# A change to a kernel

A Trainium2 kernel in Tile. Each change is traced through the code before it is run; then its result is given, and at the end why.

## The inputs

From the reference program:

~~~python
D_MODEL = 1024
BATCH = 1
SEQ = 2048
DEPTH = 1
ATT_HEADS = 8
ATT_KV_HEADS = 2
ATT_HEAD_DIM = 128
ATT_GROUP = ATT_HEADS // ATT_KV_HEADS
ROPE_THETA = 500000.0
ROPE_FRACTION = 4
IDX_HEADS = 4
IDX_DIM = 64
TOPK_MAX = 256
Q_BLOCK = 128
SSM_EXPAND = 2
SSM_D_INNER = SSM_EXPAND * D_MODEL
SSM_HEAD_DIM = 64
SSM_HEADS = SSM_D_INNER // SSM_HEAD_DIM
SSM_GROUPS = 4
SSM_STATE = 128
SSM_CONV = 4
SSM_CHUNK = 128
N_BRANCHES = 2
EPS = 1e-6
ATT_Q_DIM = ATT_HEADS * ATT_HEAD_DIM
ATT_KV_DIM = ATT_KV_HEADS * ATT_HEAD_DIM
ATT_ROT_DIM = ATT_HEAD_DIM // ROPE_FRACTION
IDX_ROT_DIM = IDX_DIM // ROPE_FRACTION
SSM_CONV_DIM = SSM_D_INNER + 2 * SSM_GROUPS * SSM_STATE
IN_SPLITS = (ATT_Q_DIM, ATT_KV_DIM, ATT_KV_DIM, ATT_Q_DIM, IDX_HEADS * IDX_DIM, IDX_DIM, IDX_HEADS,
             SSM_D_INNER, SSM_CONV_DIM, SSM_HEADS, N_BRANCHES * D_MODEL)
IN_DIM = sum(IN_SPLITS)
kernel_name = "hybrid_dsa_mamba2_gated_block"
_drawn_inputs = setup_inputs
def setup_inputs(seed: int = 0) -> dict:
    key = jax.random.key(seed)
    ks = jax.random.split(key, 24)
    nrm = jax.random.normal
    f32 = jnp.float32
    dt0 = jnp.exp(jax.random.uniform(ks[14], (DEPTH, SSM_HEADS), dtype=f32)
                  * (np.log(0.1) - np.log(0.001)) + np.log(0.001))
    return {
        "x": nrm(ks[0], (BATCH, SEQ, D_MODEL), f32),
        "c": nrm(ks[1], (BATCH, D_MODEL), f32),
        "positions": jnp.broadcast_to(jnp.arange(SEQ, dtype=jnp.int32)[None, :], (BATCH, SEQ)),
        "ada_w": nrm(ks[2], (DEPTH, D_MODEL, 3 * D_MODEL), f32) * (0.5 * D_MODEL ** -0.5),
        "ada_b": nrm(ks[3], (DEPTH, 3 * D_MODEL), f32) * 0.01,
        "norm_g": 1.0 + 0.1 * nrm(ks[4], (DEPTH, D_MODEL), f32),
        "w_in": nrm(ks[5], (DEPTH, D_MODEL, IN_DIM), f32) * D_MODEL ** -0.5,
        "q_norm_g": 1.0 + 0.1 * nrm(ks[6], (DEPTH, ATT_HEAD_DIM), f32),
        "k_norm_g": 1.0 + 0.1 * nrm(ks[7], (DEPTH, ATT_HEAD_DIM), f32),
        "idx_k_ln_g": 1.0 + 0.1 * nrm(ks[8], (DEPTH, IDX_DIM), f32),
        "idx_k_ln_b": 0.01 * nrm(ks[9], (DEPTH, IDX_DIM), f32),
        "conv_w": nrm(ks[10], (DEPTH, SSM_CONV, SSM_CONV_DIM), f32) * SSM_CONV ** -0.5,
        "conv_b": 0.01 * nrm(ks[11], (DEPTH, SSM_CONV_DIM), f32),
        "dt_bias": dt0 + jnp.log(-jnp.expm1(-dt0)),
        "a_log": jnp.log(jax.random.uniform(ks[12], (DEPTH, SSM_HEADS), f32, 1.0, 16.0)),
        "d_skip": 1.0 + 0.1 * nrm(ks[13], (DEPTH, SSM_HEADS), f32),
        "ssm_norm_g": 1.0 + 0.1 * nrm(ks[15], (DEPTH, SSM_D_INNER), f32),
        "w_branch_att": nrm(ks[16], (DEPTH, ATT_Q_DIM, D_MODEL), f32) * ATT_Q_DIM ** -0.5,
        "w_branch_ssm": nrm(ks[17], (DEPTH, SSM_D_INNER, D_MODEL), f32) * SSM_D_INNER ** -0.5,
        "w_out": nrm(ks[18], (DEPTH, D_MODEL, D_MODEL), f32) * D_MODEL ** -0.5,
    }
def setup_inputs(seed=0):
    import zlib
    import numpy as np
    out = dict(_drawn_inputs(seed))
    spreads = {}
    factors = {'ada_b': 8.0,
     'q_norm_g': 8.0,
     'k_norm_g': 8.0,
     'idx_k_ln_g': 8.0,
     'idx_k_ln_b': 42.59,
     'conv_b': 8.0,
     'd_skip': 5.792,
     'ssm_norm_g': 3.251}
    for name, (base, spread) in spreads.items():
        noise = np.random.default_rng([zlib.crc32(name.encode()), seed]).standard_normal(out[name].shape)
        drawn = base * np.exp(spread * noise) if base else spread * noise
        out[name] = jnp.asarray(drawn.astype(out[name].dtype))
    for name, factor in factors.items():
        out[name] = (out[name] * factor).astype(out[name].dtype)
    return out
~~~

## The kernel

This version passes the check below. Parts that the changes do not touch are left out, as marked.

~~~python
import math
from contextlib import ExitStack
import numpy as _np
import concourse.bass as bass
import concourse.tile as tile
from concourse import mybir
import concourse._compat as _compat
def _warn_once_fixed(msg, *args, **kwargs):
    pass
_compat.warn_once_per_call_stack = _warn_once_fixed
_compat.log.warn_once_per_call_stack = _warn_once_fixed
try:
    bass.log.warn_once_per_call_stack = _warn_once_fixed
except Exception:
    pass
F32 = mybir.dt.float32
F32R = mybir.dt.float32r
BF16 = mybir.dt.bfloat16
I32 = mybir.dt.int32
U8 = mybir.dt.uint8
I8 = mybir.dt.int8
AF = mybir.ActivationFunctionType
OP = mybir.AluOpType
AX = mybir.AxisListType
PSUM = bass.MemoryType.PSUM
DRAM = bass.MemoryType.DRAM
P = 128
D = 1024
KC = D // P
HD = 128
NH = 8
ROPE_HALF = 16
IH = 4
ID = 64
IDX_HALF = 8
SH = 32
SG = 4
SP = 64
EPS = 1e-6
THETA = 500000.0
BIG = 1e30
LOWEST = -3.0e38
C_Q, C_K, C_V, C_ZA = 0, 1024, 1280, 1536
C_QI, C_DT, C_G = 2560, 8004, 8036
C_ZS, C_X, C_B, C_C = 2884, 4932, 6980, 7492
def inv_freq(rot):
    return _np.power(_np.float32(THETA), -(_np.arange(0, rot, 2, dtype=_np.float32) / _np.float32(rot))).astype(_np.float32)
RATE_B = 0.4
BG_PS = dict(tr=2, bg=4)
MM_PS = dict(mm=2)
SC_T = "bg"
Q_T = "tr"
RB_T = "tr"
OUT_T = ("bg", "bg")
ATT_PS = dict(ao=1, tx=1)
TURNS = ["tr", "tr", "tx"]
RA = 1.1
ORDER = lambda n: list(range(n))
LAG = 0
ADA = 7
PK = (4.0, 4.0)
PQ = (3.8, 3.8)
PX = (2.8, 2.8)
PZ = (4.0, 4.0)
PA = (4.0, 4.0)
PG = (4.0, 3.6)
PT = 1.0
SCY = 8.0
RSX = "gpsimd"
RSI = "vector"
RSK = "vector"
RSQ = "vector"
RSS = ("vector", "vector")
PB = 0
ASB = (7, 7)
YR = ("vector", "gpsimd")
ECB = ("vector", "gpsimd")
XTB = 2
TB = (2, 2, 3)
SSDC = (3.5, 2, 2)
OUTN = (1, 1, 1, 1)
YT = 1
SEB = 2
SYB = 5
RBD = 2
ZR = "gpsimd"
XB = 2
WE = "vector"
HD_V = (8, 8)
HD_P = (0, 0)
TURN = 2
WB = 8
RAW = 3
class Layer:
    def __init__(self, ctx, tc, a, out):
        self.ctx, self.tc, self.nc, self.a, self.out = ctx, tc, tc.nc, a, out
        self.S = a["x"].shape[1]
        self.HT = self.S // 2
        self.NT = self.S // P
        self.topk = min(256, self.S // 4)
        self.dram = ctx.enter_context(tc.tile_pool(name="scratch", bufs=1, space=DRAM))
        self.const = ctx.enter_context(tc.tile_pool(name="const", bufs=1))
        self.bg, self.credit, self.done, self.ps = [], 0.0, set(), {}
        self.later = 0
    def pump(self, us):
        self.credit = min(self.credit + us * self.scale, 40.0)
        main = self.tc.cur_priority
        self.tc.cur_priority = max(self.later, main + LAG)
        while self.credit > 0 and self.bg:
            try:
                r = next(self.bg[0])
                if r == 0:
                    break
                self.credit -= r
            except StopIteration:
                self.bg.pop(0)
        self.later = self.tc.cur_priority
        self.tc.cur_priority = main
    def drain(self, key=None):
        while self.bg and (key is None or key not in self.done):
            try:
                if next(self.bg[0]) == 0:
                    raise RuntimeError("background work waits for what never comes")
            except StopIteration:
                self.bg.pop(0)
    def banks(self, ctx, name, side="left", **bufs):
        pool = ctx.enter_context(self.tc.tile_pool(name=name, bufs=1, space=PSUM, side=side))
        for tag, n in bufs.items():
            self.ps[tag] = (pool, n)
    def bank(self, tag):
        pool, n = self.ps[tag]
        return pool.tile([P, 512], F32, name=tag, tag=tag, bufs=n)
    def mm3(self, ps, sh, sl, mh, ml, start, stop):
        t = self.nc.tensor
        t.matmul(ps, sh, mh, start=start, stop=False)
        t.matmul(ps, sl, mh, start=False, stop=False)
        t.matmul(ps, sh, ml, start=False, stop=stop)
    def rsqrt(self, pool, v, n, eng, eps=EPS, scale=1.0):
        nc = self.nc
        w = pool.tile([P, n], F32, name="rs_w", tag="rs_w", bufs=2)
        i = pool.tile([P, n], I32, name="rs_i", tag="rs_i", bufs=2)
        y = pool.tile([P, n], F32, name="rs_y", tag="rs_y", bufs=3)
        s = pool.tile([P, n], F32, name="rs_s", tag="rs_s", bufs=2)
        e = getattr(nc, eng)
        e.tensor_scalar(w, v, scale, eps, op0=OP.mult, op1=OP.add)
# ... lines 146 to 157 left out
    def consts(self):
        nc, a, c = self.nc, self.a, self.const
        self.ident = c.tile([P, P], F32, name="ident")
        nc.gpsimd.memset(self.ident, 0.0)
        nc.gpsimd.affine_select(self.ident, self.ident, pattern=[[-1, P]], compare_op=OP.not_equal,
                                fill=1.0, base=0, channel_multiplier=1)
        with self.tc.tile_pool(name="cvec", bufs=1) as cp:
            v = cp.tile([KC, P], F32, name="cv")
            nc.scalar.dma_start(v, a["c"].rearrange("b (k p) -> (b k) p", p=P))
            pt = self.bank("mm")
            nc.tensor.transpose(pt[:, 0:KC], v, self.ident[0:KC, 0:KC])
            self.sc = c.tile([P, KC], F32, name="sc")
            nc.scalar.activation(self.sc, pt[:, 0:KC], AF.Silu)
        self.ones = c.tile([P, P], F32, name="ones")
        nc.gpsimd.memset(self.ones, 1.0)
        self.tri = c.tile([P, P], F32, name="tri")
        nc.gpsimd.memset(self.tri, 1.0)
        nc.gpsimd.affine_select(self.tri, self.tri, pattern=[[1, P]], compare_op=OP.is_ge,
                                fill=0.0, base=0, channel_multiplier=-1)
        self.keep = c.tile([P, P], F32, name="keep")
        nc.gpsimd.memset(self.keep, 3.3e38)
        nc.gpsimd.affine_select(self.keep, self.keep, pattern=[[-1, P]], compare_op=OP.is_ge,
                                fill=LOWEST, base=0, channel_multiplier=1)
        self.cm = c.tile([P, 2 * P], BF16, name="cm")
        nc.gpsimd.memset(self.cm, 0.0)
        nc.gpsimd.affine_select(self.cm[:, P:], self.cm[:, P:], pattern=[[-1, P]], compare_op=OP.is_ge,
                                fill=-BIG, base=0, channel_multiplier=1)
    def small_vectors(self):
        nc, a, c = self.nc, self.a, self.const
        tmp = ExitStack()
        cp = tmp.enter_context(self.tc.tile_pool(name="cols", bufs=1))
        va = cp.tile([P, P], F32, name="va")
        vb = cp.tile([P, P], F32, name="vb")
# ... lines 191 to 201 left out
        self.ca = c.tile([P, P], F32, name="ca")
        self.cb = c.tile([P, P], F32, name="cb")
# ... lines 204 to 206 left out
        def bcast(name, ap, n):
            t = c.tile([P, n], F32, name=name)
            nc.scalar.dma_start(t, ap.to_broadcast([P, n]))
            return t
# ... lines 211 to 217 left out
    def rope_tables(self):
        nc, c, NT = self.nc, self.const, self.NT
        nf = ROPE_HALF + IDX_HALF
        room = self.hpool.tile([P, KC * 512], F32R, name="h_hi", tag="h_hi", bufs=self.HT // 512)
        at = [0]
        def part(n, dt=F32):
            at[0] += n
            return room.bitcast(dt)[:, at[0] - n:at[0]]
        def table(dt=F32):
            return part(NT * nf, dt).rearrange("p (t f) -> p t f", t=NT)
# ... lines 228 to 243 left out
        self.cos = c.tile([P, NT, nf], F32, name="cos")
        self.sin = c.tile([P, NT, nf], F32, name="sin")
# ... lines 246 to 261 left out
    def mod_cols(self, pool, part, bufs, bank):
        nc = self.nc
        acc = pool.tile([P, D], F32, name="adacc", tag="adacc", bufs=1 + (bufs > 4))
        ps = self.bank(bank)
        for k in range(KC):
            w = pool.tile([P, D], F32, name="adaw", tag=f"adaw{k == KC - 1}", bufs=bufs if k < KC - 1 else 1 + (bufs > 4))
# ... lines 268 to 272 left out
        for v, col, o in ((acc, self.ones[:, 0:1], 0), (w, self.sc[:, KC - 1:KC], KC)):
# ... lines 274 to 276 left out
    def modulation(self, pool, x):
        nc, c = self.nc, self.const
        self.shift = c.tile([P, KC], F32, name="shift")
        self.amp = c.tile([P, KC], F32, name="amp")
# ... lines 281 to 285 left out
        b1 = pool.tile([P, KC], F32, name="b1")
# ... lines 287 to 291 left out
    def mod_gate(self, pool):
        nc, p = self.nc, pool
        p1, p2 = self.mod_cols(pool, 2, 3, "bg")
        g = p.tile([P, P], F32, name="gcol")
        nc.vector.memset(g, 0.0)
        nc.vector.tensor_tensor(g[:, 0:KC], p1, self.gb, op=OP.add)
        nc.vector.tensor_tensor(g[:, 0:KC], p2, g[:, 0:KC], op=OP.add)
        pt = self.bank("tr")
        nc.tensor.transpose(pt[:, 0:P], g, self.ident)
        nc.vector.tensor_copy(g[0:KC], pt[0:KC, 0:P])
        nc.sync.dma_start(self.gate_d.rearrange("b (k p) -> (b k) p", p=P), g[0:KC])
    def x_pair(self, row, on_act=False):
        nc, p = self.nc, self.xpool
        x = p.tile([P, 2, D], F32, name="x", bufs=2)
        nc.sync.dma_start(x, self.a["x"][0, row:row + 2 * P, :].rearrange("(t p) d -> p t d", p=P))
        ss = p.tile([P, 2], F32, name="ss", bufs=2)
        for t in range(2):
            junk = p.tile([P, 512], F32, name="h", bufs=3)
# ... lines 310 to 317 left out
    def h_steps(self, h, x, half, tags, keep):
# ... lines 319 to 321 left out
        for k in range(0, KC, 2):
# ... lines 323 to 327 left out
            e = p.tile([P, 512], F32, name="h", bufs=3).rearrange("p (j l) -> p j l", j=2)
# ... lines 329 to 336 left out
    def h_new(self):
        sbs = self.HT // 512
        return tuple(self.hpool.tile([P, KC, 512], F32R, name=n, tag=n, bufs=sbs) for n in ("h_hi", "h_lo"))
    def h_gen(self, s, row, tags, keep=None, on_act=False):
        x = [self.x_pair(row, on_act)]
        yield
        x.append(self.x_pair(row + 256))
        h = self.h_new()
        for half in range(2):
            yield from self.h_steps(h, x[half], half, tags, keep)
        self.h[s] = h
    def h_again(self, s, src):
        nc = self.nc
        hi, lo = h = self.h_new()
        raw = lo.bitcast(F32)
        for k in range(0, KC, 2):
            nc.sync.dma_start(raw[:, k:k + 2], src[:, k:k + 2])
        yield
        for k in range(KC):
            nc.scalar.copy(hi[:, k], raw[:, k])
            nc.vector.tensor_tensor(lo[:, k], raw[:, k], hi[:, k].bitcast(F32), op=OP.subtract)
            yield
        self.h[s] = h
    def split_w(self, raw, cols=512, pool=None):
        nc, p = self.nc, pool or self.wpool
        hi = p.tile([P, 512], F32R, name="w_hi", tag="w_hi", bufs=self.wb)
        lo = p.tile([P, 512], F32R, name="w_lo", tag="w_lo", bufs=self.wb)
        nc.scalar.copy(hi[:, :cols], raw[:, :cols])
        self.w_eng.tensor_tensor(lo[:, :cols], raw[:, :cols], hi[:, :cols].bitcast(F32), op=OP.subtract)
        return hi, lo
    def w_tok(self, segs, pool=None):
        cols = sum(n for _, n in segs)
        res = []
        for k in range(KC):
            raw = self.wpool.tile([P, 512], F32, name="w_raw", tag="w_raw", bufs=RAW)
            o = 0
            for c0, n in segs:
                self.nc.sync.dma_start(raw[:, o:o + n], self.a["w_in"][0, k * P:(k + 1) * P, c0:c0 + n])
                o += n
            hi, lo = self.split_w(raw, cols, pool)
            res.append((hi[:, :cols], lo[:, :cols]))
        return res
    def w_strip(self, c0):
        res = []
        w = self.a["w_in"][0].rearrange("(k p) c -> p k c", p=P)
        for j in range(2):
            raw = self.wpool.tile([P, 512], F32, name="w_raw", tag="w_raw", bufs=RAW)
            self.nc.sync.dma_start(raw.rearrange("p (k c) -> p k c", k=4), w[:, 4 * j:4 * j + 4, c0:c0 + P])
            hi, lo = self.split_w(raw)
            for k in range(4):
                res.append((hi[:, k * P:(k + 1) * P], lo[:, k * P:(k + 1) * P]))
        return res
    def proj_tok(self, w, t):
        cols = w[0][0].shape[1]
        ps = self.bank("mm")
        hi, lo = self.h[t // 4]
        s = slice((t % 4) * P, (t % 4 + 1) * P)
        for k in range(KC):
            self.mm3(ps[:, :cols], hi[:, k, s], lo[:, k, s], w[k][0], w[k][1], k == 0, k == KC - 1)
        return ps
    def proj_strip(self, w, s):
        ps = self.bank("mm")
        hi, lo = self.h[s]
        for k in range(KC):
            self.mm3(ps, w[k][0], w[k][1], hi[:, k], lo[:, k], k == 0, k == KC - 1)
        return ps
    def rope(self, pool, x1, x2, t0, nt, half, heads):
# ... lines 404 to 408 left out
        t1, t2 = (pool.tile([P, nt * heads * half], F32, name=n, tag=n, bufs=1).rearrange(
# ... lines 410 to 416 left out
    def indexer_inputs(self, hf, w, g, beside):
        nc, p = self.nc, self.work
        nt = self.HT // P
        if hf not in self.dt:
            self.dt[hf] = self.const.tile([P, nt, SH], F32, name=f"dt{hf}")
        if True:
            t0 = hf * nt + 4 * g
            e = p.tile([P, 4, 324], F32, name="ie", bufs=1)
# ... lines 425 to 435 left out
            qd = self.dram.tile([4 * P, 256], F32, name=f"qi{hf}_{g}")
# ... lines 437 to 439 left out
            kd = p.tile([P, 4, 2, ID], F32, name="kd", bufs=1)
            k = kd[:, :, 0]
            mu = p.tile([P, 4], F32, name="mu", bufs=2)
            var = p.tile([P, 4], F32, name="var", bufs=2)
# ... lines 444 to 460 left out
            h = p.tile([P, 512], F32R, name="kih", bufs=1)
# ... lines 462 to 464 left out
    def pieces(self, n):
        res, o = [], 0
        while n - o > 0:
            m = min(512, n - o)
            if 0 < n - o - m < 256:
                m = n - o - 256 if n - o >= 512 else m
            res.append((o, m))
            o += m
        return res
    def index_scores(self, b, sc):
        nc, p = self.nc, self.spool
        n = (b + 1) * P
        q = p.tile([P, IH, 2, ID], F32, name="iq", bufs=1)
# ... lines 478 to 483 left out
        qh = p.tile([P, 512], F32R, name="iqh", bufs=1)
        ql = p.tile([P, 512], F32R, name="iql", bufs=1)
        nc.scalar.copy(qh, ps)
        nc.vector.tensor_tensor(ql, ps, qh.bitcast(F32), op=OP.subtract)
        for o, m in self.pieces(n):
            for h in range(IH):
# ... lines 490 to 493 left out
                r = p.tile([P, 512], F32, name="relu", bufs=2)
# ... lines 495 to 503 left out
    def scores_of(self, blocks, tag):
        buf = self.spool.tile([P, 2048], F32, name="score" + tag, bufs=1)
        sc, o = [], 0
        for b in blocks:
            sc.append(buf[:, o:o + (b + 1) * P])
            o += (b + 1) * P
            yield from self.index_scores(b, sc[-1])
        return sc
    def small(self, n, dt, name):
        return self.spool.tile([P, n], dt, name=name, bufs=2)
    def count(self, sc, thr, op, cnt):
        for i, x in enumerate(sc):
            n = x.shape[1]
            junk = self.spool.tile([P, 2048], U8, name="junk", bufs=1)
            t = thr if isinstance(thr, float) else thr[:, i:i + 1]
            self.nc.vector.tensor_scalar(junk[:, :n], x, t, 0.0, op0=op, op1=OP.add, accum_out=cnt[:, i:i + 1])
# ... lines 520 to 533 left out
    def search_sign(self, sc):
# ... lines 535 to 540 left out
        def signs(thr):
            for i, x in enumerate(sc):
                n = x.shape[1]
                junk = self.spool.tile([P, 2048], I8, name="sjunk", bufs=1)
                nc.scalar.activation(junk[:, :n], x, AF.Sign, scale=-1.0, bias=thr[:, i:i + 1],
                                     accum_out=sg[:, i:i + 1])
# ... lines 547 to 581 left out
    def choose(self, blocks, sc, T):
# ... lines 583 to 589 left out
        for i, b in enumerate(blocks):
            prev = None
            t1 = tf[:, i:i + 1]
            for o in range(0, (b + 1) * P, 512):
                m = min(512, (b + 1) * P - o)
                s = sc[i][:, o:o + m]
                eq = p.tile([P, 512], F32, name="eq", bufs=1)[:, :m]
                pre = p.tile([P, 512], F32, name="pre", bufs=2)[:, :m]
                self.done.add(f"mask{b}" if o + m == (b + 1) * P else None)
                sel = p.tile([P, 512], BF16, name="sel", bufs=2)[:, :m]
# ... lines 600 to 607 left out
    def select(self, bd, ba):
        sd = yield from self.scores_of(bd, "d")
        sa = yield from self.scores_of(ba, "a")
        runs = [self.search_exact(sd)]
        cost = sum(x.shape[1] for x in sd) * 1.05e-3 + 0.14 * len(sd) + 0.3
        if ba:
            runs.append(self.search_sign(sa))
            cost += 0.3
        T = [None, None]
        live = [0, 1][:len(runs)]
        while live:
            for r in list(live):
                try:
                    next(runs[r])
                except StopIteration as e:
                    T[r] = e.value
                    live.remove(r)
            yield cost
        yield from self.choose(bd, sd, T[0])
        if ba:
            yield from self.choose(ba, sa, T[1])
    def qk_norm(self, src, t0, nt, heads, g):
        nc, p = self.nc, self.work
        ss = p.tile([P, nt * heads], F32, name="qss", tag="qss", bufs=2)
        xh = src.rearrange("p t (h d) -> p t h d", d=HD)
        for t in range(nt):
            for h in range(heads):
                junk = p.tile([P, HD], BF16, name="qjunk", tag="qjunk", bufs=1)
# ... lines 636 to 642 left out
    def kv(self, hf, w, tiles, beside=iter(())):
        nc, p = self.nc, self.work
        nt = self.HT // P
        for t in tiles:
            t0 = hf * nt + t
            ke = p.tile([P, 2, 256], F32, name="ke", bufs=1)
            vh = p.tile([P, 2, 256], F32R, name="vh", bufs=1)
            vl = p.tile([P, 2, 256], F32R, name="vl", bufs=1)
# ... lines 651 to 660 left out
            for h in range(2):
# ... lines 662 to 664 left out
                kh = p.tile([P, 256], F32R, name="kh", bufs=1)
                kl = p.tile([P, 256], F32R, name="kl", bufs=1)
# ... lines 667 to 671 left out
    def queries(self, hf):
        nc, p = self.nc, self.work
        nt = self.HT // P
        for c in range(2):
            w = self.w_tok([(C_Q + 512 * c, 512)])
            for t in range(0, nt, 2):
                qe = p.tile([P, 2, 512], F32, name="qe", bufs=2)
# ... lines 679 to 685 left out
    def z_ssm(self, hf):
        nc, p = self.nc, self.work
        nt = self.HT // P
        for c in range(4):
            w = self.w_tok([(C_ZS + 512 * c, 512)])
            for t in range(nt):
                ps = self.proj_tok(w, t)
                e = p.tile([P, 512], F32, name="ev", tag="ev", bufs=2)
                nc.scalar.activation(e, ps, AF.Silu)
                nc.scalar.dma_start(self.zs[hf][t * P:(t + 1) * P, c * 512:(c + 1) * 512], e)
                self.pump(PZ[hf])
    def strip_jobs(self, hf, kind):
        if kind == "xbc":
            return [(C_X + j * P, self.xbc_unit, (hf, j)) for j in range(24)]
        if kind == "z":
            return [(C_ZA + j * P, self.plain_unit, (j, AF.Silu, self.za[hf], PA[hf])) for j in range(8)]
        return [(C_G + j * P, self.plain_unit, (j, AF.Copy, self.gt[hf], PG[hf])) for j in range(16)]
    def strips(self, jobs):
        for c0, unit, args in jobs:
            w = self.w_strip(c0)
            for s in range(self.HT // 512):
                unit(self.proj_strip(w, s), s, *args)
    def strip_block(self, jobs, ws, s, beside=iter(())):
        for (_, unit, args), w in zip(jobs, ws):
            unit(self.proj_strip(w, s), s, *args)
            for _ in range(-(-10 // len(jobs))):
                next(beside, None)
        for _ in beside:
            pass
    def plain_unit(self, ps, s, j, func, dst, us):
        nc, p = self.nc, self.work
        e = p.tile([P, 512], F32, name="ev", tag="ev", bufs=2)
        nc.scalar.activation(e, ps, func)
        nc.scalar.dma_start(dst[j * P:(j + 1) * P, s * 512:(s + 1) * 512], e)
        self.pump(us)
    def xbc_unit(self, ps, s, hf, j):
        nc, p = self.nc, self.work
        sbs = self.HT // 512
        xr = p.tile([P, 515], F32, name="xr", bufs=2)
# ... lines 725 to 732 left out
        y = p.tile([P, 512], F32, name="cv", bufs=2)
# ... lines 734 to 742 left out
        if j < 20:
# ... lines 744 to 746 left out
            e = p.tile([P, 512], F32, name="ev", tag="ev", bufs=2)
# ... lines 748 to 752 left out
    def ssd_scalars(self, hf):
# ... lines 754 to 756 left out
        with self.tc.tile_pool(name=f"dts{hf}", bufs=1, side="right") as p:
            x = self.dt[hf].rearrange("p t h -> p (t h)")
            u = p.tile([P, m], F32, name="u")
            z = p.tile([P, m], F32, name="z")
            z2 = p.tile([P, m], F32, name="z2")
# ... lines 762 to 776 left out
            adt = p.tile([P, nt, SH], F32, name="adt")
            nc.vector.tensor_tensor(adt, self.dt[hf], self.neg_a[:, None, :].to_broadcast([P, nt, SH]), op=OP.mult)
            adt = adt.rearrange("p t h -> p (t h)")
            ps = self.bank("bg")
            nc.tensor.matmul(ps[:, :m], self.tri, adt, start=True, stop=True)
            sv = (p if hf else c).tile([P, 4, m], F32, name="sv", tag="sv", bufs=1)
            acf, ea, cd, ddf = (sv[:, i] for i in range(4))
            nc.vector.tensor_copy(acf, ps[:, :m])
            ps = self.bank("bg")
            nc.tensor.matmul(ps[:, :m], self.ones, adt, start=True, stop=True)
            nc.scalar.activation(ea, acf, AF.Exp)
            nc.scalar.activation(cd, ps[:, :m], AF.Exp)
            nc.vector.tensor_tensor(ddf, ps[:, :m], acf, op=OP.subtract)
            nc.vector.tensor_scalar(ddf, ddf, 0.0, None, op0=OP.min)
            nc.scalar.activation(ddf, ddf, AF.Exp)
            if hf:
                nc.sync.dma_start(self.sv_d, sv)
            else:
                self.sv[0] = sv
            for o in range(0, m, P):
                pt = self.bank("tr")
                nc.tensor.transpose(pt[:, :P], acf[:, o:o + P], self.ident)
                e = p.tile([P, P], F32, name="ae", bufs=2)
                nc.vector.tensor_copy(e, pt[:, :P])
                nc.sync.dma_start(self.acT[hf][o:o + P], e)
    def ssd_chunk(self, hf, c):
        first = hf == 0 and c == 0
        last = hf == 1 and c == self.HT // P - 1
        ss = self.ssd_pool.tile([P, SG], F32, name="sss", bufs=2)
        ys = []
        for g in range(SG):
            u = self.ssd_group(hf, c, g, first, last, ss[:, g:g + 1])
            next(u)
            yield SSDC[0]
            yield from self.ssd_rest()
            self.live = (u, hf, c, ss, ys)
    def ssd_rest(self):
        if self.live:
            u, hf, c, ss, ys = self.live
            self.live = None
            next(u)
            yield SSDC[1]
            ys.append(next(u))
            yield SSDC[2]
            if self.outs:
                self.ssd_out(*self.outs.pop(0))
            if len(ys) == SG:
                r = self.rsqrt(self.ssd_pool, ss, SG, RSS[self.attending], scale=1.0 / 512)
                self.outs += [(hf, c, g, ys[g], r[:, g:g + 1]) for g in range(SG)]
                yield 0.6
    def ssd_flush(self):
        yield from self.ssd_rest()
        while self.outs:
            self.ssd_out(*self.outs.pop(0))
            yield 0.6
    def ssd_group(self, hf, c, g, first, last, ss):
        nc, p = self.nc, self.ssd_pool
        ac, ea, cd, ds = (self.sv[hf][:, i].rearrange("p (t h) -> p t h", h=SH) for i in range(4))
        idle = nc.gpsimd if self.attending else nc.vector
        tk = slice(c * P, (c + 1) * P)
        hs = slice(8 * g, 8 * g + 8)
        gs = slice(g * P, (g + 1) * P)
        b3 = [P, 8, SP]
        def spread(v):
            return v[:, :, None].to_broadcast(b3)
        def heads(v):
            return v.rearrange("p (h d) -> p h d", h=8)
        e = p.tile([P, 8, P], F32, name="se", bufs=SEB)
        r0 = c * SH + 8 * g
        nc.sync.dma_start(e, self.acT[hf][r0:r0 + 8].rearrange("h l -> (h l)")[None, :].to_broadcast([P, 8 * P]).rearrange(
            "p (h l) -> p h l", h=8))
        bT, cT, bt = (p.tile([P, P], F32, name=n, bufs=2) for n in ("bT", "cT", "bt"))
        nc.sync.dma_start(bT, self.bT[hf][gs, tk])
        nc.sync.dma_start(cT, self.cT[hf][gs, tk])
        nc.sync.dma_start(bt, self.bt[hf][tk, gs])
        x = p.tile([P, 512], F32, name="sx", bufs=XB)
        z = p.tile([P, 512], F32, name="sz", bufs=2)
        nc.sync.dma_start(x, self.xs[hf][tk, g * 512:(g + 1) * 512])
        nc.sync.dma_start(z, self.zs[hf][tk, g * 512:(g + 1) * 512])
        ch, cl, bh, bl = (p.tile([P, P], F32R, name=n, bufs=2) for n in ("ch", "cl", "bh", "bl"))
        for s, h, l in ((cT, ch, cl), (bt, bh, bl)):
            nc.scalar.copy(h, s)
            nc.gpsimd.tensor_tensor(l, s, h.bitcast(F32), op=OP.subtract)
        dv = HD_V[self.attending]
        k = dv + HD_P[self.attending]
        for h in range(8):
            col = ac[:, c, 8 * g + h:8 * g + h + 1]
            if h < k:
                (nc.vector if h < dv else nc.gpsimd).tensor_scalar(e[:, h], e[:, h], col, 0.0, op0=OP.subtract, op1=OP.min)
            else:
                nc.scalar.activation(e[:, h], e[:, h], AF.Relu, bias=col, scale=-1.0)
        if k:
            nc.scalar.activation(e[:, :k], e[:, :k], AF.Exp)
        if k < 8:
            nc.scalar.activation(e[:, k:], e[:, k:], AF.Exp, scale=-1.0)
        ps = self.bank("bg")
        nc.tensor.matmul(ps[:, :P], bT, cT, start=True, stop=True)
        cbm = p.tile([P, P], F32, name="cbm", bufs=2)
        nc.vector.tensor_tensor(cbm, ps[:, :P], self.tri, op=OP.mult)
        getattr(nc, ECB[self.attending]).tensor_tensor(e, e, cbm[:, None, :].to_broadcast([P, 8, P]), op=OP.mult)
        xt = p.tile([P, 512], F32, name="sxt", bufs=XTB)
        nc.gpsimd.tensor_tensor(heads(xt), heads(x), spread(self.dt[hf][:, c, hs]), op=OP.mult)
        nc.gpsimd.tensor_tensor(heads(x), heads(x), spread(self.dsk[:, hs]), op=OP.mult)
        yield
        st = self.state[:, g]
        y = p.tile([P, 512], F32, name="sy", bufs=SYB)
        if not first:
            sh = p.tile([P, 512], F32R, name="sth", tag="shi", bufs=2)
            sl = p.tile([P, 512], F32R, name="stl", tag="slo", bufs=2)
            nc.scalar.copy(sh, st)
            nc.gpsimd.tensor_tensor(sl, st, sh.bitcast(F32), op=OP.subtract)
            yo = self.bank("bg")
            self.mm3(yo, ch, cl, sh, sl, True, True)
            nc.vector.tensor_tensor(heads(y), heads(yo), spread(ea[:, c, hs]), op=OP.mult)
        yd = self.bank("bg")
        for h in range(8):
# ... lines 893 to 897 left out
        if not last:
            xw = p.tile([P, 512], F32, name="sxw", bufs=1)
            xh = p.tile([P, 512], F32R, name="sxh", tag="shi", bufs=2)
            xl = p.tile([P, 512], F32R, name="sxl", tag="slo", bufs=2)
# ... lines 902 to 911 left out
        idle.tensor_tensor(y, y, z, op=OP.mult)
        nc.scalar.activation(z, y, AF.Square, accum_out=ss)
        yield y
    def ssd_out(self, hf, c, g, y, r):
        nc, p = self.nc, self.ssd_pool
        tk = slice(c * P, (c + 1) * P)
        getattr(nc, YR[self.attending]).tensor_scalar(y, y, r, None, op0=OP.mult)
        pt = self.bank(OUT_T[self.attending])
        for k in range(4):
            nc.tensor.transpose(pt[:, k * P:(k + 1) * P], y[:, k * P:(k + 1) * P], self.ident)
        yt = p.tile([P, 512], F32, name="yt", bufs=YT)
        nc.scalar.copy(yt, pt)
        nc.scalar.dma_start(self.yT[hf][g * 512:(g + 1) * 512, tk].rearrange("(k c) l -> c k l", c=P),
                            yt.rearrange("p (k l) -> p k l", k=4))
    def load_kv(self, kv, g, hf):
        nc, HT, nt = self.nc, self.HT, self.HT // P
        p = self.apool
        for n, src in (("kT_hi", self.k_hi), ("kT_lo", self.k_lo)):
            t = p.tile([P, HT], F32R, name=f"{n}{hf}")
            nc.sync.dma_start(t.bitcast(F32), src[hf][g])
            kv[n, hf] = t
        for n, src in (("vt_hi", self.v_hi), ("vt_lo", self.v_lo)):
            t = p.tile([P, nt, HD], F32R, name=f"{n}{hf}")
            nc.sync.dma_start(t.bitcast(F32), src[hf][:, g * HD:(g + 1) * HD].rearrange("(t p) c -> p t c", p=P))
            kv[n, hf] = t
    def key_pieces(self, n):
        HT = self.HT
        res = [(0, o, o, m) for o, m in self.pieces(min(n, HT))]
        if n > HT:
            res += [(1, o, HT + o, m) for o, m in self.pieces(n - HT)]
        return res
    def att_prep(self, g, b, kv):
        nc, p = self.nc, self.apool
        nt = self.HT // P
        hf, t = divmod(b, nt)
        n = (b + 1) * P
        tk = slice(t * P, (t + 1) * P)
        q = p.tile([P, 512], F32, name="aq", bufs=2)
# ... lines 950 to 952 left out
        else:
            mask = p.tile([P, self.S], BF16, name="am", bufs=2)[:, :n]
# ... lines 955 to 958 left out
        qh = p.tile([P, 512], F32R, name="qh", bufs=2)
        ql = p.tile([P, 512], F32R, name="ql", bufs=2)
        nc.scalar.copy(qh, pt)
        nc.vector.tensor_tensor(ql, pt, qh.bitcast(F32), op=OP.subtract)
        z = p.tile([P, 512], F32, name="az", bufs=2)
        nc.sync.dma_start(z.rearrange("p (h l) -> p h l", h=4),
                          self.za[hf][g * 512:(g + 1) * 512, tk].rearrange("(h d) l -> d h l", d=HD))
        sums = p.tile([P, 8], F32, name="asum", bufs=2)
        return dict(g=g, b=b, kv=kv, hf=hf, n=n, tk=tk, mask=mask, qh=qh, ql=ql, z=z, sums=sums, pr=[])
    def att_scores(self, u):
        nc, p = self.nc, self.apool
        n, kv = u["n"], u["kv"]
        HT = self.HT
        pcs = self.key_pieces(n)
        parts = [(0, min(n, HT))] + ([(HT, n - HT)] if n > HT else [])
        for i in range(4):
            s = [p.tile([P, HT], F32, name=f"as{t}", tag=f"as{t}", bufs=ASB[t])[:, :m]
                 for t, (_, m) in zip((0, 1) if len(parts) > 1 else (u["b"] % 2,), parts)]
            mx = p.tile([P, 8], F32, name="amx", bufs=2)
# ... lines 978 to 986 left out
            nm = p.tile([P, 1], F32, name="anm", bufs=2)
# ... lines 988 to 994 left out
    def att_values(self, u):
# ... lines 996 to 1006 left out
        else:
            row = self.dram.tile([4, P], F32, name=f"rs{g}_{b}")
            nc.sync.dma_start(row.rearrange("h q -> q h"), sums)
            rb = p.tile([P, 4, P], F32, name="ar", bufs=1)
# ... lines 1011 to 1013 left out
        def turned(j):
            pt = self.bank(self.turns[j % len(self.turns)])
            for i in range(4):
                nc.tensor.transpose(pt[:, i * P:(i + 1) * P], u["pr"][i][j // nt][:, j % nt * P:(j % nt + 1) * P], self.ident)
            ph = p.tile([P, 512], F32R, name="ph", bufs=3)
            pl = p.tile([P, 512], F32R, name="pl", bufs=3)
            nc.scalar.copy(ph, pt)
            nc.vector.tensor_tensor(pl, pt, ph.bitcast(F32), op=OP.subtract)
            return ph, pl
        ahead = turned(0)
# ... lines 1024 to 1037 left out
        def start(k):
            g, b = todo[k]
            if b in self.mask:
                self.drain(f"mask{b}")
            u = self.att_prep(g, b, kv[g])
            for hf in range(2):
                if ("kT_hi", hf) not in kv[g] and b >= hf * nt - (2 if g == 0 else 0):
                    self.load_kv(kv[g], g, hf)
            return u, self.att_scores(u), 4 * len(self.key_pieces(u["n"]))
# ... lines 1047 to 1066 left out
    def prep_w(self, pool, tag, bufs, src, g=None):
        nc, p = self.nc, pool
        raw = p.tile([P, 512], F32, name="bw", tag="bw", bufs=2)
        nc.sync.dma_start(raw, src)
        hi = p.tile([P, 512], F32R, name=tag + "h", tag=tag + "h", bufs=bufs)
        lo = p.tile([P, 512], F32R, name=tag + "l", tag=tag + "l", bufs=bufs)
# ... lines 1073 to 1079 left out
    def w_early(self, mh, k):
        return self.prep_w(self.wa, "wa", 8, self.a["w_branch_att"][0, k * P:(k + 1) * P, mh * 512:(mh + 1) * 512])
    def w_late(self, mh, k):
        src = self.a["w_branch_ssm"][0, k * P:(k + 1) * P, mh * 512:(mh + 1) * 512]
        return self.prep_w(self.wbp, "wb", 20, src, self.ca[:, 48 + k:49 + k])
    def w_last(self, c, k):
        src = self.a["w_out"][0, k * P:(k + 1) * P, c * 512:(c + 1) * 512]
        return self.prep_w(*((self.wa, "wa", 8) if c == 0 else (self.wbp, "wb", 20)), src)
    def split_m(self, src, shape=None):
        nc, p = self.nc, self.tb
        raw = p.tile([P, 512], F32, name="bm", bufs=TB[0])
        nc.sync.dma_start(raw if shape is None else raw.rearrange("p (k l) -> p k l", k=shape), src)
        hi = p.tile([P, 512], F32R, name="bmh", bufs=TB[1])
        lo = p.tile([P, 512], F32R, name="bml", bufs=TB[2])
        nc.scalar.copy(hi, raw)
        nc.vector.tensor_tensor(lo, raw, hi.bitcast(F32), op=OP.subtract)
        return hi, lo
    def branches(self):
# ... lines 1098 to 1102 left out
        for mh in range(2):
            for s in range(sbs):
# ... lines 1105 to 1108 left out
                for br, (nk, ws) in enumerate(((8, early), (16, late))):
# ... lines 1110 to 1117 left out
                    for i in range(4):
                        m0 = br * D + mh * 512 + i * P
                        g = p.tile([P, 512], F32, name="bg", bufs=4)
                        nc.sync.dma_start(g, self.gt[hf][m0:m0 + P, tk])
                        nc.scalar.activation(g, g, AF.Sigmoid)
                        if br == 0:
                            mg[i] = p.tile([P, 512], F32, name=f"mg{i}", bufs=1)
                            nc.vector.tensor_tensor(mg[i], acc[i], g, op=OP.mult)
                        else:
                            nc.vector.tensor_tensor(g, acc[i], g, op=OP.mult)
                            o = p.tile([P, 512], F32, name="mo", bufs=2)
# ... lines 1129 to 1134 left out
    def output(self):
        nc, p = self.nc, self.tp
        gate = p.tile([P, D], F32, name="gate")
        nc.sync.dma_start(gate, self.gate_d.to_broadcast([P, D]))
        for t in range(self.NT):
# ... lines 1140 to 1143 left out
            for c in range(2):
                cs = slice(c * 512, (c + 1) * 512)
                x = p.tile([P, 512], F32, name="bg", bufs=4)
                nc.sync.dma_start(x, self.a["x"][0, t * P:(t + 1) * P, cs])
                y = p.tile([P, 512], F32, name="mo", bufs=2)
# ... lines 1149 to 1157 left out
    def wait(self, *keys):
        while not all(k in self.done for k in keys):
            yield 0
    def phase_bg(self):
        tc = self.tc
        yield from self.wait("idx")
        with tc.tile_pool(name="ada2", bufs=1, side="right") as p:
            self.mod_gate(p)
        yield 10.0
        for hf in range(2):
            self.ssd_scalars(hf)
            yield SCY
        groups = self.batches(list(self.mask))
        rounds = [(groups[i], groups[i + 1] if i + 1 < len(groups) else []) for i in range(0, len(groups), 2)]
        chunks = [(hf, c) for hf in range(2) for c in range(self.HT // P)]
        def ssd_now():
            return chunks and f"ssm{chunks[0][0]}" in self.done and (self.prefer == "ssd" or not rounds)
        while rounds or chunks:
            if ssd_now():
                hf = chunks[0][0]
                if hf not in self.sv:
                    self.sv[hf] = self.const.tile([P, 4, self.HT // P * SH], F32, name="sv", tag="sv", bufs=1)
                    self.nc.sync.dma_start(self.sv[hf], self.sv_d)
                with tc.tile_pool(name=f"ssd{hf}_{chunks[0][1]}", bufs=1, side="right") as self.ssd_pool:
                    while ssd_now() and chunks[0][0] == hf:
                        yield from self.ssd_chunk(*chunks.pop(0))
                    yield from self.ssd_flush()
            elif rounds:
                with tc.tile_pool(name=f"search{len(rounds)}", bufs=1, side="right") as self.spool:
                    while rounds and not ssd_now():
                        yield from self.select(*rounds.pop(0))
            else:
                yield 0
        yield from self.wait("att")
        self.wa = self.outer.enter_context(tc.tile_pool(name="wa", bufs=1, side="right"))
        self.tb = self.outer.enter_context(tc.tile_pool(name="tb", bufs=1, side="right"))
# ... lines 1194 to 1197 left out
    def batches(self, blocks):
        left, res = sorted(blocks, reverse=True), []
        while left:
            g, room = [], 16
            for b in list(left):
                if b + 1 <= room:
                    g.append(b)
                    room -= b + 1
                    left.remove(b)
            res.append(g)
        return res
    def run(self):
# ... lines 1210 to 1212 left out
        self.qi, self.dt, self.sv, self.outs, self.live = {}, {}, {}, [], None
# ... lines 1214 to 1223 left out
        self.bT = [d([512, HT], F32, name=f"bT{i}") for i in h2]
        self.cT = [d([512, HT], F32, name=f"cT{i}") for i in h2]
        self.bt = [d([HT, 512], F32, name=f"bt{i}") for i in h2]
        self.sv_d = d([P, 4, nt * SH], F32, name="sv_d")
        self.acT = [d([nt * SH, P], F32, name=f"acT{i}") for i in h2]
        self.oT = [d([D, HT], F32, name=f"oT{i}") for i in h2]
        self.yT = [d([2 * D, HT], F32, name=f"yT{i}") for i in h2]
        self.mT = [d([D, 512], F32, name=f"mT{i}") for i in range(S // 512)]
        self.mask = {b: d([P, (b + 1) * P], BF16, name=f"mask{b}") for b in range(self.NT) if (b + 1) * P > self.topk}
        self.turn = TURN
        self.scale = 1.0
        self.attending = 0
        banks = ExitStack()
        self.banks(banks, "ps_bg", side="right", **BG_PS)
        self.outer = self.ctx
        kkp = self.ctx.enter_context(tc.tile_pool(name="kkp", bufs=1, side="right"))
        with ExitStack() as st:
# ... lines 1241 to 1243 left out
            self.wix = self.const.tile([P, self.NT, IH], F32, name="wix")
            self.halo = self.const.tile([P, 24, 3], F32, name="halo")
            self.state = self.const.tile([P, SG, 512], F32, name="state")
            self.gb = self.const.tile([P, KC], F32, name="gb")
            self.gate_d = self.dram.tile([1, D], F32, name="gate_d")
            self.h = [None] * (HT // 512)
            self.hpool = st.enter_context(tc.tile_pool(name="hpool", bufs=1))
            self.wpool = st.enter_context(tc.tile_pool(name="wpool", bufs=1))
            self.wb = WB
            self.w_eng = nc.gpsimd
            self.bg.append(self.phase_bg())
            self.kk = kkp.tile([P, S], F32R, name="kk")
            sbs = HT // 512
            blocks = [(hf, s) for hf in (1, 0) for s in range(sbs)]
            self.hs = [self.dram.tile([P, KC, 512], F32, name=f"hs{i}") for i in range(sbs)]
            with tc.tile_pool(name="xn", bufs=1) as self.xpool:
                gens = [self.h_gen(s, hf * HT + s * 512, ("tr", "bg"), self.hs[s] if hf else None, (hf, s) == blocks[0])
                        for hf, s in blocks]
                with tc.tile_pool(name="ada", bufs=1, side="right") as ada:
# ... lines 1263 to 1268 left out
                with tc.tile_pool(name="idx", bufs=1) as self.work:
# ... lines 1270 to 1278 left out
            def queries(hf):
                with tc.tile_pool(name=f"qkv{hf}", bufs=1) as self.work:
                    self.queries(hf)
            self.prefer = "search"
            with tc.tile_pool(name="strips0", bufs=1) as strips:
# ... lines 1284 to 1312 left out
            with tc.tile_pool(name="strips1", bufs=1) as self.work:
                self.strips(self.strip_jobs(1, "gate"))
        with ExitStack() as st:
            self.banks(st, "ps_att", **ATT_PS)
            self.turns = TURNS
            self.apool = st.enter_context(tc.tile_pool(name="att", bufs=1))
# ... lines 1319 to 1323 left out
        self.wbp = self.ctx.enter_context(tc.tile_pool(name="wb", bufs=1))
        self.tp = self.ctx.enter_context(tc.tile_pool(name="tail", bufs=1))
        self.branches()
        self.output()
_INS = ['x', 'c', 'positions', 'ada_w', 'ada_b', 'norm_g', 'w_in', 'q_norm_g', 'k_norm_g', 'idx_k_ln_g', 'idx_k_ln_b',
        'conv_w', 'conv_b', 'dt_bias', 'a_log', 'd_skip', 'ssm_norm_g', 'w_branch_att', 'w_branch_ssm', 'w_out']
TC = dict(schedule_with_timeline_sim=True)
def build(nc, tc, aps, out):
    with ExitStack() as ctx:
        Layer(ctx, tc, aps, out).run()
def kernel(**inputs):
# ... lines 1335 to 1338 left out
    for name in _INS:
        v = _np.ascontiguousarray(inputs[name])
        arrays[f"in_{name}_dram"] = v
        aps[name] = nc.dram_tensor(f"in_{name}_dram", v.shape, mybir.dt.from_np(v.dtype), kind="ExternalInput").ap()
    shape = inputs["x"].shape
    out = nc.dram_tensor("out_0_dram", shape, F32, kind="ExternalOutput").ap()
# ... lines 1345 to 1349 left out
~~~

## The check

Each version is built for the chip and then run in the instruction-level simulator with its race detector on. The run must end, and the outputs must be finite and agree with the reference within bounds. A version can fail by a data race, a semaphore race, a deadlock, NaN or inf, wrong values, a read of memory that it has not written, or a refusal by the build. The simulator fills memory that was never written with NaN and refuses most reads of bytes that still belong to an earlier tile. Tile gives a tile its slot at its first write; tiles of one tag take their slots in the order in which the code first writes them, while other ready work may be reordered; a deadlock over slots is found when the kernel is built.

## Change 1, to the kernel above

~~~diff
--- before.py
+++ after.py
@@ -74,20 +74,18 @@
 PB = 0
 ASB = (7, 7)
 YR = ("vector", "gpsimd")
-ECB = ("vector", "gpsimd")
 XTB = 2
 TB = (2, 2, 3)
-SSDC = (3.5, 2, 2)
+SSDC = (1.8, 2, 2)
 OUTN = (1, 1, 1, 1)
 YT = 1
-SEB = 2
+SEB = 3
 SYB = 5
 RBD = 2
 ZR = "gpsimd"
-XB = 2
+XB = 3
+ZB = 3
 WE = "vector"
-HD_V = (8, 8)
-HD_P = (0, 0)
 TURN = 2
 WB = 8
 RAW = 3
@@ -102,6 +100,7 @@
         self.const = ctx.enter_context(tc.tile_pool(name="const", bufs=1))
         self.bg, self.credit, self.done, self.ps = [], 0.0, set(), {}
         self.later = 0
+        self.ahead = None
     def pump(self, us):
         self.credit = min(self.credit + us * self.scale, 40.0)
         main = self.tc.cur_priority
@@ -789,23 +788,30 @@
             nc.vector.tensor_tensor(ddf, ps[:, :m], acf, op=OP.subtract)
             nc.vector.tensor_scalar(ddf, ddf, 0.0, None, op0=OP.min)
             nc.scalar.activation(ddf, ddf, AF.Exp)
-            if hf:
-                nc.sync.dma_start(self.sv_d, sv)
-            else:
-                self.sv[0] = sv
             for o in range(0, m, P):
                 pt = self.bank("tr")
                 nc.tensor.transpose(pt[:, :P], acf[:, o:o + P], self.ident)
                 e = p.tile([P, P], F32, name="ae", bufs=2)
                 nc.vector.tensor_copy(e, pt[:, :P])
                 nc.sync.dma_start(self.acT[hf][o:o + P], e)
-    def ssd_chunk(self, hf, c):
+            nc.vector.tensor_scalar(acf, acf, -1.0, None, op0=OP.mult)
+            if hf:
+                nc.sync.dma_start(self.sv_d, sv)
+            else:
+                self.sv[0] = sv
+    def ssd_chunk(self, hf, c, more):
         first = hf == 0 and c == 0
         last = hf == 1 and c == self.HT // P - 1
         ss = self.ssd_pool.tile([P, SG], F32, name="sss", bufs=2)
         ys = []
         for g in range(SG):
-            u = self.ssd_group(hf, c, g, first, last, ss[:, g:g + 1])
+            v = self.ahead or self.ssd_load(hf, c, g)
+            self.ahead = None
+            if g + 1 < SG:
+                self.ahead = self.ssd_load(hf, c, g + 1)
+            elif more():
+                self.ahead = self.ssd_load(hf, c + 1, 0)
+            u = self.ssd_group(hf, c, g, first, last, ss[:, g:g + 1], v)
             next(u)
             yield SSDC[0]
             yield from self.ssd_rest()
@@ -829,18 +835,10 @@
         while self.outs:
             self.ssd_out(*self.outs.pop(0))
             yield 0.6
-    def ssd_group(self, hf, c, g, first, last, ss):
+    def ssd_load(self, hf, c, g):
         nc, p = self.nc, self.ssd_pool
-        ac, ea, cd, ds = (self.sv[hf][:, i].rearrange("p (t h) -> p t h", h=SH) for i in range(4))
-        idle = nc.gpsimd if self.attending else nc.vector
         tk = slice(c * P, (c + 1) * P)
-        hs = slice(8 * g, 8 * g + 8)
         gs = slice(g * P, (g + 1) * P)
-        b3 = [P, 8, SP]
-        def spread(v):
-            return v[:, :, None].to_broadcast(b3)
-        def heads(v):
-            return v.rearrange("p (h d) -> p h d", h=8)
         e = p.tile([P, 8, P], F32, name="se", bufs=SEB)
         r0 = c * SH + 8 * g
         nc.sync.dma_start(e, self.acT[hf][r0:r0 + 8].rearrange("h l -> (h l)")[None, :].to_broadcast([P, 8 * P]).rearrange(
@@ -850,30 +848,32 @@
         nc.sync.dma_start(cT, self.cT[hf][gs, tk])
         nc.sync.dma_start(bt, self.bt[hf][tk, gs])
         x = p.tile([P, 512], F32, name="sx", bufs=XB)
-        z = p.tile([P, 512], F32, name="sz", bufs=2)
+        z = p.tile([P, 512], F32, name="sz", bufs=ZB)
         nc.sync.dma_start(x, self.xs[hf][tk, g * 512:(g + 1) * 512])
         nc.sync.dma_start(z, self.zs[hf][tk, g * 512:(g + 1) * 512])
+        return e, bT, cT, bt, x, z
+    def ssd_group(self, hf, c, g, first, last, ss, v):
+        nc, p = self.nc, self.ssd_pool
+        nac, ea, cd, ds = (self.sv[hf][:, i].rearrange("p (t h) -> p t h", h=SH) for i in range(4))
+        idle = nc.gpsimd if self.attending else nc.vector
+        hs = slice(8 * g, 8 * g + 8)
+        b3 = [P, 8, SP]
+        def spread(v):
+            return v[:, :, None].to_broadcast(b3)
+        def heads(v):
+            return v.rearrange("p (h d) -> p h d", h=8)
+        e, bT, cT, bt, x, z = v
         ch, cl, bh, bl = (p.tile([P, P], F32R, name=n, bufs=2) for n in ("ch", "cl", "bh", "bl"))
         for s, h, l in ((cT, ch, cl), (bt, bh, bl)):
             nc.scalar.copy(h, s)
             nc.gpsimd.tensor_tensor(l, s, h.bitcast(F32), op=OP.subtract)
-        dv = HD_V[self.attending]
-        k = dv + HD_P[self.attending]
         for h in range(8):
-            col = ac[:, c, 8 * g + h:8 * g + h + 1]
-            if h < k:
-                (nc.vector if h < dv else nc.gpsimd).tensor_scalar(e[:, h], e[:, h], col, 0.0, op0=OP.subtract, op1=OP.min)
-            else:
-                nc.scalar.activation(e[:, h], e[:, h], AF.Relu, bias=col, scale=-1.0)
-        if k:
-            nc.scalar.activation(e[:, :k], e[:, :k], AF.Exp)
-        if k < 8:
-            nc.scalar.activation(e[:, k:], e[:, k:], AF.Exp, scale=-1.0)
+            nc.scalar.activation(e[:, h], e[:, h], AF.Exp, bias=nac[:, c, 8 * g + h:8 * g + h + 1])
         ps = self.bank("bg")
         nc.tensor.matmul(ps[:, :P], bT, cT, start=True, stop=True)
         cbm = p.tile([P, P], F32, name="cbm", bufs=2)
         nc.vector.tensor_tensor(cbm, ps[:, :P], self.tri, op=OP.mult)
-        getattr(nc, ECB[self.attending]).tensor_tensor(e, e, cbm[:, None, :].to_broadcast([P, 8, P]), op=OP.mult)
+        nc.vector.scalar_tensor_tensor(e, e, 1.0, cbm[:, None, :].to_broadcast([P, 8, P]), op0=OP.min, op1=OP.mult)
         xt = p.tile([P, 512], F32, name="sxt", bufs=XTB)
         nc.gpsimd.tensor_tensor(heads(xt), heads(x), spread(self.dt[hf][:, c, hs]), op=OP.mult)
         nc.gpsimd.tensor_tensor(heads(x), heads(x), spread(self.dsk[:, hs]), op=OP.mult)
@@ -1179,13 +1179,16 @@
                     self.sv[hf] = self.const.tile([P, 4, self.HT // P * SH], F32, name="sv", tag="sv", bufs=1)
                     self.nc.sync.dma_start(self.sv[hf], self.sv_d)
                 with tc.tile_pool(name=f"ssd{hf}_{chunks[0][1]}", bufs=1, side="right") as self.ssd_pool:
-                    while ssd_now() and chunks[0][0] == hf:
-                        yield from self.ssd_chunk(*chunks.pop(0))
+                    while self.ahead or (ssd_now() and chunks[0][0] == hf):
+                        hf, c = chunks.pop(0)
+                        yield from self.ssd_chunk(hf, c, lambda: ssd_now() and chunks[0][0] == hf)
                     yield from self.ssd_flush()
             elif rounds:
                 with tc.tile_pool(name=f"search{len(rounds)}", bufs=1, side="right") as self.spool:
                     while rounds and not ssd_now():
                         yield from self.select(*rounds.pop(0))
+                if not rounds:
+                    self.kk_room.close()
             else:
                 yield 0
         yield from self.wait("att")
@@ -1236,7 +1239,8 @@
         banks = ExitStack()
         self.banks(banks, "ps_bg", side="right", **BG_PS)
         self.outer = self.ctx
-        kkp = self.ctx.enter_context(tc.tile_pool(name="kkp", bufs=1, side="right"))
+        self.kk_room = ExitStack()
+        kkp = self.kk_room.enter_context(tc.tile_pool(name="kkp", bufs=1, side="right"))
         with ExitStack() as st:
             self.banks(st, "ps_mm", **MM_PS)
             self.consts()
~~~

### Trace

1. Hunks in order.
- Constants: `ECB`, `HD_V`, `HD_P` removed; `SSDC[0]` 3.5 to 1.8; `SEB` 2 to 3; `XB` 2 to 3; new `ZB = 3`.
- `__init__`: new `self.ahead = None`.
- `ssd_scalars`: the store to `sv_d` and `self.sv[0] = sv` move below the transposes; `acf` (`sv[:, 0]`) is negated in place on VectorE.
- `ssd_chunk`: loads of the next group are issued one group ahead; tags `se`, `bT`, `cT`, `bt`, `sx`, `sz`.
- `ssd_load`: split out of `ssd_group`; `sz` gets `ZB` slots.
- `ssd_group`: subtract, min 0, Exp becomes Exp with bias `nac`; the multiply by `cbm` becomes `scalar_tensor_tensor` with min 1.0.
- `phase_bg`: new loop condition, the `more` lambda, `self.kk_room.close()`.
- `run`: `kkp` enters its own `ExitStack`.

2. Removed names. The printed uses of `ECB`, `HD_V`, `HD_P` and `ac` are all deleted by the diff. Lines 893 to 897 and 902 to 911 of `ssd_group` are left out, so any use of `tk` or `gs` there cannot be seen.

3. Sign of `nac`. The transposes `nc.tensor.transpose(pt[:, :P], acf[:, o:o + P], self.ident)` read `acf` before the new `tensor_scalar(acf, acf, -1.0, ...)`, and `ea` and `ddf` read it earlier still. Tile tracks write-after-read on the tile `sv`, so `acT` holds +acf and `sv[:, 0]` holds −acf. The DMA to `sv_d` now follows the negation, so half 1 also reloads −acf. The activation computes `func(scale * in + bias)`, which gives exp(acT[h, l] − ac[p]), the same difference as the old `subtract`.

4. Range of that difference. `self.tri[p, j]` is 1 where j − p ≥ 0, and `matmul(ps, self.tri, adt)` gives ac[j] = sum of adt over p ≤ j. `adt = dt * neg_a` is negative, so ac falls along the 128 tokens of a chunk. In `e[p, h, l]`, l ≥ p gives a difference ≤ 0. For l < p the difference is positive, and these are the entries that `cbm = ps * self.tri` zeroes. The old code clamped them with `op1=OP.min` against 0.0 before Exp. The new code has no clamp ahead of Exp.

5. Does the Exp overflow? fp32 exp overflows above about 88.7. The largest argument is at l = 0, p = 127: A times the sum of dt over 127 tokens. A = exp(`a_log`) is uniform on [1, 16]. The base dt0 is log-uniform on [0.001, 0.1]. The lines that form dt (762 to 776) are left out; `dt_bias` is the inverse softplus of dt0, so dt = softplus(projection + `dt_bias`). The projection has a spread near 1, since `w_in` is scaled by `D_MODEL ** -0.5` and the normed input is of order 1. For small dt0 the mean of dt is then about dt0·e^0.5 = 1.65·dt0.
- Small head: dt0 = 0.002, A = 4 gives 127 × 0.0033 × 4 = 1.7.
- Middle head: dt0 = 0.01, A = 8.5 gives 127 × 0.0165 × 8.5 = 17.8.
- Large head: dt0 = 0.06, A = 12 gives 127 × 0.09 × 12 = 137, above 88.7.
Overflow needs A·dt0 above roughly 0.45. For A = 16 that means dt0 > 0.028, 28% of the log range; for A = 10, dt0 > 0.045, 17%; for A ≤ 4.5, none. The average is near 14% per head, so among 32 heads none overflowing has chance 0.86^32, under 1%. Some heads pass 88.7 in nearly every chunk, chunk 0 included.

6. What follows the overflow? `nc.scalar.activation(e[:, h], e[:, h], AF.Exp, bias=...)` writes +inf into the tile `se` when evaluated as true fp32 exp. The Trainium skill's page "ScalarE: Activation LUTs" describes clamping of out-of-range inputs in the profile stage, but it does not give exp's result for a finite argument of 137, so a finite saturation is not established. The next instruction on `e` is `scalar_tensor_tensor(e, e, 1.0, cbm..., op0=OP.min, op1=OP.mult)`: min(inf, 1.0) = 1.0, times `cbm` = 0 below the diagonal, gives 0. No inf times 0 is formed, and on the kept side min(exp(d), 1) equals exp(min(d, 0)). The outputs would be right, but an inf is written to SBUF and read as an operand on the way, which the failure class for non-finite values covers.

7. Operands of the new instructions. The bias is a `[P, 1]` fp32 SBUF column starting at partition 0, legal for ScalarE. The `scalar_tensor_tensor` has two SBUF inputs, `e` and the broadcast `cbm`, both starting at partition 0, so the quadrant hang in the Trainium skill's "VectorE: DVE Perf Modes" cannot form. Each input has two free dimensions, and the scalar is an immediate.

8. Slots with prefetch. At trip g the code order is load(g+1), first part of group g, then `ssd_rest` of group g−1.
- g = 0 of chunk 0: load 0 takes slot 0, load 1 slot 1; first part 0.
- g = 1: load 2 takes slot 2 of `se`, `sx`, `sz`; first part 1; rest 0 frees slot 0.
- g = 2: load 3 needs the slot of group 0, whose last printed reader (`AF.Square` on `z`) was traced in trip 1.
Three tiles are live (g−1, g, g+1) against 3 slots. For `bT`, `cT`, `bt` with 2 slots, load g+1 needs tile g−1, whose readers (the matmul and the hi/lo splits) lie in first part g−1, already traced. The slot waits point backwards only, so there is no cycle.

9. Chunk boundary. At g = 3 `more()` evaluates `ssd_now() and chunks[0][0] == hf` after the pop. For c = 7 of half 0, `chunks[0]` is (1, 0), the test is false, and nothing is loaded ahead. For c = 7 of half 1, `chunks` is empty and `ssd_now()` is falsy. If `self.prefer` changes after a prefetch, `while self.ahead or ...` runs the next chunk in the same pool, so no prefetched tile outlives `ssd_pool`. The index c + 1 stays within 0 to 7.

10. `kk_room.close()`. It runs after the `search` pool exits with `rounds` empty, and the `elif rounds` branch is never entered again, so it closes once. The pools `ada2`, `dts`, `ssd` and `search` on the right side are closed at that point, and `wa`, `tb` open later. The readers of `self.kk` sit in left-out lines of `index_scores`; `select` is its only printed caller path and has finished. The pool `ada` opens and closes in `run` before the pool `idx` opens; only the lines inside it are left out.

11. Space. `ssd_pool` grows by 4 KiB (`se`), 2 KiB (`sx`) and 2 KiB (`sz`) per partition, 8 KiB in all. Closing `kkp` returns 2048 × 4 B = 8 KiB, but only after the last search round. Whether an SSD pool opens before that depends on `self.prefer`, set in left-out lines, so the total cannot be formed and a refusal stays possible.

12. Weighing. Slots, loop ends, signs and operands close. A space refusal would come first but is only possible. The overflow of Exp on the masked side follows from the input distribution on every schedule, since the clamp moved from before Exp to after it. The min removes the inf one instruction later, so a pass remains if only outputs are tested for finiteness or if exp saturates. The forecast is an inf in `se` on the way, met at the first group that holds a head with large A·dt.

Verdict before the run: it produces NaN or inf (chance of passing: 40 in 100).

### Result

The version produced NaN or inf.

~~~text
NonfiniteError: dt.float32@se_10662_set+896:[[1024, 128], [1, 128]]_acted has 2747 nonfinite elements, 16.766357421875%
~~~

## Trying a fix

Steps 5, 6 and 12 found it. In `se_10662`, offset 896 is 7 × 128, so the failing slice is `e[:, 7]`, written by `AF.Exp` with bias `nac`; 2747 of its 16384 entries overflowed. The repair is to clamp the difference before Exp.

~~~diff
--- before.py
+++ after.py
@@ -869,5 +869,6 @@
             nc.gpsimd.tensor_tensor(l, s, h.bitcast(F32), op=OP.subtract)
         for h in range(8):
-            nc.scalar.activation(e[:, h], e[:, h], AF.Exp, bias=nac[:, c, 8 * g + h:8 * g + h + 1])
+            nc.vector.tensor_scalar(e[:, h], e[:, h], nac[:, c, 8 * g + h:8 * g + h + 1], 0.0, op0=OP.add, op1=OP.min)
+        nc.scalar.activation(e, e, AF.Exp)
         ps = self.bank("bg")
         nc.tensor.matmul(ps[:, :P], bT, cT, start=True, stop=True)
~~~

Adding `nac` and taking the minimum with 0.0 hands Exp only arguments at or below zero, the values of the version that passed, so no inf can form. The later min with 1.0 stays harmless. No tile, slot or byte is added, and the build already accepted the space and slots. What remains is a fault hidden behind the inf, in the prefetch, the `sv_d` store or the closing of `kk_room`; the trace of those holds, so a pass is likely. Chance of passing: 90 in 100.

The patched version passed the check.

The run confirms that clamping the difference before Exp removes the inf, and that the prefetch, the `sv_d` store and `kk_room.close()` pass beside it; the patched version was not run on a chip. The patch cures the fault. It gives up the bias inside Exp: VectorE again takes each head's difference, and one Exp follows. The later min against 1.0 stays, now redundant, and no run tested it alone.

## Why change 1 failed

The rule comes from the check: an activation's own result must be finite, so `op0=OP.min` against 1.0 in the next instruction comes too late. Before the change, `op0=OP.subtract, op1=OP.min` with 0.0 kept every argument of Exp at or below 0, on the masked entries too.

On a chip, min against 1.0 would likely turn the inf or any large saturated value into 1.0 before the zero in `cbm`, so likely only the checker objects (not run).

The trace in hindsight. The forecast was right. Steps 4 to 6 decided it. Two details are wrong, and neither moved the verdict. Step 8 calls `AF.Square` the last printed reader of `z`, but that activation writes `z`; the last printed reader is `idle.tensor_tensor(y, y, z, op=OP.mult)` just before it, traced in the same trip. Step 11 says that `self.prefer` is set in left-out lines, but `run` prints `self.prefer = "search"`; only a later change of it could be hidden. Step 5 rested on the left-out lines that form dt and on an estimated projection spread; its per-head rate stays an estimate. The result settles step 12's doubt: the simulator tests the activation's result, and its exp does not saturate. It also settles step 11: the build found space. No build error came of the uses of `tk` or `gs` that step 2 could not rule out, and the pass of the patched version bears out the signs of step 3 and the slots and loop ends of steps 8 to 10.

To carry over. When a change moves a clamp from before an Exp activation to after it, compute the largest argument on the masked entries from the input ranges. Above about 88.7 the simulator stops on the inf in the activation's result, even if the next instruction would remove it.
